# A change to a kernel

A Trainium2 kernel in Tile for eight cores. Each change is traced through the code before it is run; then its result is given, and at the end why.

## The inputs

From the reference program:

~~~python
D_MODEL = 1024
BATCH = 1
SEQ = 1024
DEPTH = 1
D_A = 2 * D_MODEL
CHUNK = 128
G_A = D_A // 128
N_HEADS_B = 8
HEAD_DIM_B = 128
D_B = N_HEADS_B * HEAD_DIM_B
PATTERNS = ((128, 1), (512, 4), (2048, 16))
N_SIDE = 64
BLK = 64
NEG = -1e30
EPS = 1e-6
SPLIT_WIDTHS = (D_A, D_A, D_A, D_B, D_B, D_B, D_B, D_MODEL, D_MODEL)
N_IN = sum(SPLIT_WIDTHS)
SPLIT_OFFS = tuple(int(o) for o in np.cumsum(SPLIT_WIDTHS)[:-1])
kernel_name = "hybrid_gmlp_dilated_attn_encoder"
_first_inputs = setup_float32
_narrow_inputs = setup_float32
_drawn_inputs = setup_float32
def setup_float32(seed: int = 0) -> dict:
    key = jax.random.key(0)
    ks = jax.random.split(key, 14)
    f32 = jnp.float32
    nrm = lambda k, shape, scale: jax.random.normal(k, shape, f32) * scale
    return {
        "x": jax.random.normal(ks[0], (BATCH, SEQ, D_MODEL), f32),
        "w_in": nrm(ks[1], (DEPTH, D_MODEL, N_IN), D_MODEL ** -0.5),
        "b_gate": nrm(ks[2], (DEPTH, 2 * D_MODEL), 0.02),
        "g_pre": 1.0 + nrm(ks[3], (DEPTH, D_MODEL), 0.02),
        "g_post": 1.0 + nrm(ks[4], (DEPTH, D_MODEL), 0.02),
        "sgu_ln_g": 1.0 + nrm(ks[5], (DEPTH, D_A), 0.02),
        "sgu_ln_b": nrm(ks[6], (DEPTH, D_A), 0.02),
        "w_spatial": nrm(ks[7], (DEPTH, G_A, CHUNK, CHUNK), CHUNK ** -0.5),
        "b_spatial": 1.0 + nrm(ks[8], (DEPTH, G_A, CHUNK), 0.1),
        "w_proj_a": nrm(ks[9], (DEPTH, D_A, D_MODEL), D_A ** -0.5),
        "w_proj_b": nrm(ks[10], (DEPTH, D_B, D_MODEL), D_B ** -0.5),
        "w_out": nrm(ks[11], (DEPTH, D_MODEL, D_MODEL), D_MODEL ** -0.5),
    }
def setup_float32(seed=0):
    import zlib
    import numpy as np
    out = dict(_first_inputs(seed))
    spreads = {}
    factors = {}
    for name, (base, spread) in spreads.items():
        noise = np.random.default_rng([zlib.crc32(name.encode()), seed]).standard_normal(out[name].shape)
        drawn = base * np.exp(spread * noise) if base else spread * noise
        out[name] = __import__('jax').numpy.asarray(drawn.astype(out[name].dtype))
    for name, factor in factors.items():
        out[name] = (out[name] * factor).astype(out[name].dtype)
    return out
def setup_float32(seed=0):
    out = dict(_narrow_inputs(seed))
    wider = {'b_gate': 11.25, 'g_post': 4.57, 'sgu_ln_g': 6.56, 'sgu_ln_b': 6.38}
    for name, times in wider.items():
        mean = out[name].mean()
        out[name] = (mean + times * (out[name] - mean)).astype(out[name].dtype)
    return out
def setup_float32(seed=0):
    import zlib
    import numpy as np
    out = dict(_drawn_inputs(seed))
    spreads = {}
    factors = {}
    for name, (base, spread) in spreads.items():
        noise = np.random.default_rng([zlib.crc32(name.encode()), seed]).standard_normal(out[name].shape)
        drawn = base * np.exp(spread * noise) if base else spread * noise
        out[name] = __import__('jax').numpy.asarray(drawn.astype(out[name].dtype))
    for name, factor in factors.items():
        out[name] = (out[name] * factor).astype(out[name].dtype)
    return out
def setup_inputs():
    return {k: jnp.asarray(v).astype(jnp.bfloat16) for k, v in setup_float32(0).items()}
~~~

## The kernel

This version passes the check below.

~~~python
import numpy as np
import concourse.bass as bass
from concourse import mybir
from concourse.kernels.custom_comms.operand import DstId, remote_transfer
from concourse.libnrt import (
    PhysicalAddress,
    get_dma_mask_from_physical,
    logical_to_physical_core_id,
)
from concourse.kernels.custom_comms.mesh import (
    tile_mesh_allgather_device,
    tile_mesh_alltoall_device,
)
BF = mybir.dt.bfloat16
F32 = mybir.dt.float32
AF = mybir.ActivationFunctionType
OP = mybir.AluOpType
GROUPS = [list(range(8))]
D, S, NH = 1024, 1024, 8
DA = 2048
EPS = 1e-6
NTB = 480
TW = 3 * 256 + NTB
ET = mybir.EngineType
def input_shard_spec():
    a8 = ("core_a", "core_b", "hbm")
    return {
        "x": (None, a8, None),
        "b_gate": (None, a8),
        "sgu_ln_g": (None, a8),
        "sgu_ln_b": (None, a8),
        "w_spatial": (None, a8, None, None),
        "b_spatial": (None, a8, None),
    }
def bias_tables():
    row = np.arange(128)
    tq = (4 * (row % 32) + row // 32)[:, None]
    w = np.arange(256)[None, :]
    d = np.abs(w - 64 - tq)
    n = np.abs(np.arange(NTB)[None, :] - 224 - (row % 32)[:, None])
    cnt = (n <= 64).astype(np.float64) + (n % 4 == 0)
    out = np.empty((NH, 128, TW), np.float32)
    for h in range(NH):
        slope = 2.0 ** (-8.0 * (h + 1) / NH)
        for v, ok in enumerate((w >= 64, w >= 0, w < 192)):
            out[h, :, 256 * v:256 * (v + 1)] = np.where((d <= 64) & ok, -slope * d, -1e30)
        out[h, :, 768:] = np.where(cnt > 0, -slope * 4 * n + np.log(np.maximum(cnt, 1)), -1e30)
    return out
def rank0_route(arm):
    rank = arm.logical % 8
    dst = logical_to_physical_core_id(arm.logical - rank, arm.node_id_4, trn_type="TRN2")
    pa = PhysicalAddress.from_phys(dst)
    return rank, pa.rid, pa.pnc, get_dma_mask_from_physical(arm.pa.phys, dst)
def kernel(tc, ins, outs):
    nc = tc.nc
    V, A, P, T, SP = nc.vector, nc.scalar, nc.gpsimd, nc.tensor, nc.sync
    x = ins["x"][0]
    w_in = ins["w_in"][0]
    out = outs[0][0]
    tabs = nc.inline_tensor(bias_tables(), name="attn_bias")
    pairs = nc.inline_tensor(np.tile(np.eye(32, dtype=np.float32) / D, (4, 4)), name="pairs")
    pid = nc.partition_id()
    with (
        tc.sbuf_pool(name="c", bufs=1) as c,
        tc.sbuf_pool(name="w2", bufs=2) as w2,
        tc.sbuf_pool(name="w3", bufs=3) as w3,
        tc.psum_pool(name="mm", bufs=4) as pm,
        tc.psum_pool(name="ps", bufs=4) as pss,
        tc.manual_schedule(engines={ET.PE, ET.Activation, ET.DVE, ET.SP}),
    ):
        xs = [c.tile([128, 512], BF, name=f"xs{i}") for i in range(2)]
        SP.dma_start(xs[0][:], x[:, 0:512])
        A.dma_start(xs[1][:], x[:, 512:1024])
        g8 = c.tile([8, 128], BF, name="g8")
        SP.dma_start(g8[:], ins["g_pre"][0].rearrange("(k p) -> k p", k=8))
        A.preload_act_table_set("natural_log_exp_and_others")
        wi = w_in.rearrange("(k p) n -> p k n", p=128)
        def wload(name, off, width, **kw):
            t = c.tile([128, 8, width], BF, name=name, **kw)
            SP.dma_start(t[:], wi[:, :, bass.ds(pid * width + off, width)])
            return t
        w_u = wload("w_u", 0, 256)
        wpa, wpbs, wos = [], [], []
        def late(lst, name, tag, shape, src, hook=False):
            t = c.tile(shape, BF, name=name, tag=tag)
            if hook:
                V.memset(t[:, 0, 0:1], 0.0)
            SP.dma_start(t[:], src)
            lst.append(t)
        def ld_pa(i):
            late(wpa, f"wpa{i}", f"wpa{i}", [128, 4, 1024],
                 ins["w_proj_a"][0].rearrange("(k p) n -> p k n", p=128)[:, 4 * i:4 * i + 4, :], i == 0)
        def ld_pb(i):
            late(wpbs, f"wpb{i}", f"wpb{i}", [128, 2, 1024],
                 ins["w_proj_b"][0].rearrange("(k p) n -> p k n", p=128)[:, 2 * i:2 * i + 2, :])
        def ld_o():
            t = c.tile([128, 8, 1024], BF, name="wo", tag="xTr")
            for i in range(2):
                ks = slice(4 * i, 4 * i + 4)
                SP.dma_start(t[:, ks], ins["w_out"][0].rearrange("(k p) n -> p k n", p=128)[:, ks, :])
                wos.append(t[:, ks])
        ones = c.tile([128, 128], F32, name="ones")
        V.memset(ones[:], 1.0)
        idb = c.tile([128, 128], BF, name="idb")
        P.affine_select(idb[:], ones[:], [[-1, 128]], OP.is_equal, 0.0, base=0, channel_multiplier=1)
        zero = c.tile([128, 512], BF, name="zero")
        V.memset(zero[:], 0.0)
        eps4 = c.tile([128, 1], F32, name="eps4")
        V.memset(eps4[:], 4 * EPS)
        pw = pm.tile([128, 512], F32, name="mm")
        def warm(n):
            for i in range(n):
                T.matmul(pw[:], zero[:, 0:128], zero[:], start=True, stop=True)
        warm(3)
        xt = c.tile([128, 8, 8, 8, 16], BF, name="xt", tag="xall")
        xTr = c.tile([128, 8, 1024], BF, name="xTr", tag="xTr")
        xTw = c.tile([128, 8, 1088], BF, name="xT")
        xT = xTw[:, :, 0:1024]
        vg = c.tile([128, 8, 256], BF, name="vg")
        vb = c.tile([128, 8, 128], BF, name="vb")
        st = c.tile([128, 8, 2], F32, name="st")
        ss = c.tile([128, 3], F32, name="ss")
        junk = c.tile([128, 1024], BF, name="junk", tag="ya")
        A.activation(junk[:, 0:512], xs[0][:], AF.Square, scale=D ** -0.5, accum_out=ss[:, 0:1])
        V.tensor_tensor_reduce(junk[:, 512:1024], xs[1][:], xs[1][:], 1.0 / D, EPS, OP.mult, OP.add, ss[:, 1:2])
        pt = pss.tile([128, 8, 128], BF, name="big")
        for k in range(4):
            T.transpose(pt[:, k, :], xs[0][:, 128 * k:128 * (k + 1)], idb[:])
        pg = pss.tile([128, 8], BF, name="big")
        T.transpose(pg[:], g8[:], idb[0:8, 0:8])
        gcol = c.tile([128, 8], BF, name="gcol")
        V.tensor_copy(gcol[:], pg[:])
        for k in range(4):
            T.transpose(pt[:, 4 + k, :], xs[1][:, 128 * k:128 * (k + 1)], idb[:])
        A.activation(ss[:, 2:3], ss[:, 0:1], AF.Ln, bias=ss[:, 1:2])
        A.activation(ss[:, 2:3], ss[:, 2:3], AF.Exp, scale=-0.5)
        xrs = []
        dgr = c.tile([128, 128], F32, name="dgr")
        for o, n in ((0, 1), (1, 1), (2, 2), (4, 4)):
            xr = c.tile([128, n, 8, 16], BF, name=f"xr{o}")
            V.tensor_tensor(
                xr[:].rearrange("p i k t -> p k i t"),
                pt[:, :, 16 * o:16 * (o + n)].rearrange("p k (i t) -> p k i t", t=16),
                gcol[:].unsqueeze(2).unsqueeze(3).broadcast_to([128, 8, n, 16]), OP.mult,
            )
            xrs += [xr[:, i] for i in range(n)]
            if o == 2:
                V.tensor_scalar(dgr[:], idb[:], ss[:, 2:3], None, OP.mult)
        warm(3)
        pr_ = pss.tile([128, 128], F32, name="big")
        T.matmul(pr_[:], ones[:], dgr[:], start=True, stop=True)
        rrow = c.tile([128, 128], F32, name="rrow")
        A.copy(rrow[:], pr_[:])
        A.preload_act_table_set("gelu_apprx_tanh_and_others")
        warm(1)
        rall = c.tile([128, 8, 128], F32, name="rall", tag="f4")
        rc = c.tile([128, 8, 1], F32, name="rc")
        sends = [(xt[:, i], xt[:, i].rearrange("p r k t -> p r (k t)"), xrs[i].rearrange("p k t -> p (k t)")) for i in range(8)]
        sends[6:6] = [(rall[:], rall[:], rrow[:])]
        sends[8:8] = [(rc[:], rc[:], ss[:, 2:3])]
        with tc.collective(replica_groups=GROUPS, shared_outs=[xt[:], rall[:], rc[:]], sems=len(sends)) as cc:
            incs = [
                cc.remote_dma_broadcast_einops(dst, src, remote_sem=cc.sems[i], repeat="R p f -> S p R f")
                for i, (_, dst, src) in enumerate(sends)
            ]
            for i, (got, _, _) in enumerate(sends):
                cc.wait_inc(cc.sems[i], incs[i], acquire=[got])
        def spread(i):
            V.tensor_copy(xTr[:].rearrange("p k (r i t) -> p i r k t", r=8, i=8)[:, i], xt[:, i])
        def scale(eng, b):
            ts = slice(128 * b, 128 * (b + 1))
            eng.tensor_tensor(xTw[:, :, ts], xTr[:, :, ts], rall[:, b, :].unsqueeze(1).broadcast_to([128, 8, 128]), OP.mult)
        for i in range(5):
            spread(i)
        w_va = c.tile([128, 8, 256], BF, name="w_va")
        V.memset(w_va[:, 0, 0:1], 0.0)
        for ks in (slice(0, 4), slice(4, 8)):
            SP.dma_start(w_va[:, ks, :], wi[:, ks, bass.ds(pid * 256 + DA, 256)])
        w_qk = c.tile([128, 2, 8, 128], BF, name="w_qk")
        w_vz = c.tile([128, 2, 8, 128], BF, name="w_vz")
        w_q, w_k, w_vb, w_zb = w_qk[:, 0], w_qk[:, 1], w_vz[:, 0], w_vz[:, 1]
        def hload(t, o):
            SP.dma_start(t, wi[:, :, bass.ds(pid * 128 + 3 * DA + 1024 * o, 128)])
        hload(w_k, 1)
        hload(w_q, 0)
        hload(w_vb, 2)
        bias = c.tile([128, TW], F32, name="bias")
        SP.dma_start(bias[:], tabs[bass.ds(pid, 1), :, :].rearrange("o p x -> (o p) x"))
        w_z = wload("w_z", 2 * DA, 256)
        hload(w_zb, 3)
        w_g = wload("w_g", 3 * DA + 4 * 1024, 256)
        ws = c.tile([128, 2, 128], BF, name="ws")
        SP.dma_start(ws[:], ins["w_spatial"][0].rearrange("g p q -> p g q"))
        bs = c.tile([128, 2, 128], BF, name="bs")
        SP.dma_start(bs[:], ins["b_spatial"][0:1, :, :].broadcast_to([128, 2, 128]))
        lng = c.tile([128, 256], BF, name="lng")
        SP.dma_start(lng[:], ins["sgu_ln_g"][0:1, :].broadcast_to([128, 256]))
        lnb = c.tile([128, 256], BF, name="lnb")
        SP.dma_start(lnb[:], ins["sgu_ln_b"][0:1, :].broadcast_to([128, 256]))
        bg = c.tile([128, 2], BF, name="bg")
        SP.dma_start(bg[:], ins["b_gate"][0].rearrange("(m p) -> p m", p=128), allow_slow_non_contiguous=True)
        gpost = c.tile([128, 256], BF, name="gpost")
        xown = c.tile([128, 4, 256], BF, name="xown")
        xo = x.rearrange("(c p) f -> p c f", c=4)
        for d in range(4):
            SP.dma_start(gpost[32 * d:32 * (d + 1), :], ins["g_post"][0:1, 256 * d:256 * (d + 1)].broadcast_to([32, 256]))
            SP.dma_start(xown[32 * d:32 * (d + 1), :, :], xo[:, :, 256 * d:256 * (d + 1)])
        pm2 = c.tile([128, 128], F32, name="pm2")
        SP.dma_start(pm2[:], pairs[:, :])
        uz = c.tile([128, 2, 1024], BF, name="uz")
        zb = c.tile([128, 1024], BF, name="zb")
        for h in range(2):
            pu = [pm.tile([128, 4, 128], F32, name="mm") for m in range(2)]
            for q in range(4):
                i = 4 * h + q
                for m in range(2):
                    for k in range(8):
                        T.matmul(pu[m][:, q, :], w_u[:, k, 128 * m:128 * (m + 1)], xt[:, i, :, k, :],
                                 start=(q + k == 0), stop=(k == 7), skip_group_check=True)
            for m in range(2):
                um = w2.tile([128, 4, 8, 16], F32, name="um", tag="sb")
                V.tensor_tensor(
                    um[:], pu[m][:].rearrange("p i (r t) -> p i r t", t=16),
                    rall[:].rearrange("p r (i t) -> p i r t", i=8)[:, 4 * h:4 * h + 4], OP.mult,
                )
                A.activation(
                    uz[:, m, :].rearrange("p (r i t) -> p i r t", r=8, i=8)[:, 4 * h:4 * h + 4], um[:], AF.Gelu_apprx_tanh,
                )
            if h == 0:
                for i in range(5, 8):
                    spread(i)
        for b in range(5):
            scale(V, b)
        for b in range(5, 8):
            scale(P, b)
        V.tensor_copy(xTw[:, :, 1024:1088], xTw[:, :, 0:64])
        for i in range(4):
            pv = pm.tile([128, 2, 256], F32, name="mm")
            for q, ks in ((0, 0), (1, 0), (0, 4), (1, 4)):
                b = 2 * i + q
                for k in range(ks, ks + 4):
                    T.matmul(pv[:, q, :], xTr[:, k, 128 * b:128 * (b + 1)], w_va[:, k, :],
                             start=(q + k == 0), stop=(k == 7), skip_group_check=True)
            for b in (2 * i, 2 * i + 1):
                A.activation(vg[:, b, :], pv[:, b % 2, :], AF.Gelu_apprx_tanh, scale=rc[:, b, :])
                s6 = w2.tile([128, 6], F32, name="s6")
                V.bn_stats(s6[:], vg[:, b, :])
                V.bn_aggr(st[:, b, :], s6[:])
        bgh = c.tile([128, 2], F32, name="bgh")
        P.tensor_scalar(bgh[:], bg[:], 0.5, None, OP.mult)
        m2 = c.tile([128, 8], F32, name="m2")
        V.tensor_tensor(m2[:], st[:, :, 0], st[:, :, 0], OP.mult)
        V.tensor_tensor(st[:, :, 1], st[:, :, 1], m2[:], OP.add)
        sta = c.tile([128, 8, 16], F32, name="sta")
        tile_mesh_allgather_device(
            tc, sta[:], st[:].rearrange("p b s -> p (b s)"), "R p f -> S p R f", replica_groups=GROUPS
        )
        for i in range(4):
            ld_pa(i)
        def proj(w, m, h):
            p = pm.tile([128, 512], F32, name="mm")
            for k in range(8):
                T.matmul(p[:], w[:, k, 128 * m:128 * (m + 1)], xT[:, k, 512 * h:512 * (h + 1)], start=(k == 0), stop=(k == 7))
            return p
        qT = c.tile([128, 8, 4, 32], BF, name="qT")
        kT = c.tile([128, 1152], BF, name="kT")
        kc = c.tile([128, 4, 256], BF, name="kc")
        V.memset(kT[:, 0:64], 0.0)
        V.memset(kT[:, 1088:1152], 0.0)
        for h in range(2):
            p = proj(w_k, 0, h)
            A.copy(kT[:, 64 + 512 * h:64 + 512 * (h + 1)], p[:])
            V.tensor_copy(kc[:, :, 128 * h:128 * (h + 1)], p[:].rearrange("e (n r) -> e r n", r=4))
        for h in range(2):
            p = proj(w_q, 0, h)
            A.mul(qT[:, 4 * h:4 * h + 4, :, :], p[:].rearrange("e (b n r) -> e b r n", b=4, r=4), 128 ** -0.5)
        wsT = c.tile([128, 2, 128], BF, name="wsT")
        for g in range(2):
            p = pss.tile([128, 128], BF, name="big")
            T.transpose(p[:], ws[:, g, :], idb[:])
            A.mul(wsT[:, g, :], p[:], 0.5)
        V.tensor_scalar(bs[:], bs[:], 0.5, None, OP.mult)
        sum2 = c.tile([128, 16], F32, name="sum2")
        V.tensor_reduce(sum2[:], sta[:].rearrange("p r f -> p f r"), axis=mybir.AxisListType.X, op=OP.add)
        V.tensor_scalar(sum2[:], sum2[:], 0.125, None, OP.mult)
        mv = sum2[:].rearrange("p (b s) -> p b s", s=2)
        var = c.tile([128, 8], F32, name="var")
        V.tensor_tensor(var[:], mv[:, :, 0], mv[:, :, 0], OP.mult)
        V.tensor_tensor(var[:], mv[:, :, 1], var[:], OP.subtract)
        V.tensor_scalar(var[:], var[:], 0.0, EPS, OP.max, OP.add)
        rstd = c.tile([128, 8], F32, name="rstd")
        A.preload_act_table_set("natural_log_exp_and_others")
        A.activation(rstd[:], var[:], AF.Ln)
        A.activation(rstd[:], rstd[:], AF.Exp, scale=-0.5)
        for b in range(8):
            P.tensor_scalar(vg[:, b, :], vg[:, b, :], mv[:, b, 0:1], rstd[:, b:b + 1], OP.subtract, OP.mult)
        P.tensor_tensor(vg[:], vg[:], lng[:].unsqueeze(1).broadcast_to([128, 8, 256]), OP.mult)
        P.tensor_tensor(vg[:], vg[:], lnb[:].unsqueeze(1).broadcast_to([128, 8, 256]), OP.add)
        A.preload_act_table_set("exp_and_others")
        PT = c.tile([128, 8, 4, 128], BF, name="PT", tag="xall")
        vbc = c.tile([128, 2, 4, 128], BF, name="vbc")
        vd = nc.dram_tensor("vd", [1024, 128], BF)
        mns, prs, ls, pss_ = {}, {}, {}, {}
        def scores(b0):
            bs4 = range(b0, b0 + 4)
            for b in bs4:
                pss_[b] = pss.tile([128, 512], F32, name="big")
                T.matmul(pss_[b][:, 0:256], qT[:, b, :, :].rearrange("e r n -> e (r n)"), kT[:, 128 * b:128 * b + 256],
                         start=True, stop=True, skip_group_check=True)
            for b in bs4:
                for r in range(4):
                    T.matmul(pss_[b][32 * r:32 * (r + 1), 256:512], qT[:, b, r, :], kc[:, r, :],
                             start=True, stop=True, skip_group_check=True, tile_position=(0, 32 * r))
        def smax(b):
            ps = pss_[b]
            sb = w2.tile([128, 512], F32, name="sb", tag="sb")
            mx = w2.tile([128, 2], F32, name="mx")
            v = 256 * (0 if b == 0 else 2 if b == 7 else 1)
            o = 768 + 224 - 32 * b
            V.tensor_tensor_reduce(sb[:, 0:256], ps[:, 0:256], bias[:, v:v + 256], -1.0, 3e38, OP.add, OP.min, mx[:, 0:1])
            V.tensor_tensor_reduce(sb[:, 256:512], ps[:, 256:512], bias[:, o:o + 256], -1.0, mx[:, 0:1], OP.add, OP.min, mx[:, 1:2])
            pr = prs[b] = w3.tile([128, 512], BF, name="pr")
            ls[b] = w3.tile([128, 1], F32, name="l")
            A.activation(pr[:], sb[:], AF.Exp, bias=mx[:, 1:2], scale=-1.0, accum_out=ls[b][:])
        dgs = {}
        def snorm(b):
            rl = w2.tile([128, 1], F32, name="rl")
            V.reciprocal(rl[:], ls[b][:])
            dgs[b] = w3.tile([128, 128], BF, name="dg")
            V.tensor_scalar(dgs[b][:], idb[:], rl[:], None, OP.mult)
        def ptrans(b):
            pt = pm.tile([128, 4, 128], F32, name="mm")
            for i in range(4):
                T.matmul(pt[:, i, :], prs[b][:, 128 * i:128 * (i + 1)], dgs[b][:], start=True, stop=True, skip_group_check=True)
            A.copy(PT[:, b, :, :], pt[:])
        def vb_half(h):
            p = pm.tile([128, 4, 128], F32, name="mm")
            for q in range(4):
                i = 4 * h + q
                for k in range(8):
                    kw = dict(start=(q + k == 0), stop=(k == 7), skip_group_check=True)
                    T.matmul(p[:, q, :], xTw[:, k, 64 + 128 * i:192 + 128 * i], w_vb[:, k, :], **kw)
            V.tensor_copy(vb[:, 4 * h:4 * h + 4, :], p[:])
        def z_step(m, h):
            hs = slice(512 * h, 512 * (h + 1))
            p = proj(w_z, m, h)
            th = w2.tile([128, 512], BF, name="th")
            A.activation(th[:], p[:], AF.Tanh, scale=0.5)
            def rest():
                zs = w2.tile([128, 512], BF, name="zs")
                V.scalar_tensor_tensor(zs[:], th[:], 1.0, p[:], OP.add, OP.mult)
                V.tensor_tensor(uz[:, m, hs], uz[:, m, hs], zs[:], OP.mult)
            return rest
        def zb_step(h):
            p = proj(w_zb, 0, h)
            th = w2.tile([128, 512], BF, name="th")
            A.activation(th[:], p[:], AF.Tanh, scale=0.5)
            return lambda: V.scalar_tensor_tensor(zb[:, 512 * h:512 * (h + 1)], th[:], 1.0, p[:], OP.add, OP.mult)
        gl = c.tile([128, 8, 2, 128], BF, name="gl")
        gate8 = c.tile([128, 8, 2, 128], BF, name="gate8")
        gate = gate8[:].rearrange("p r i t -> p (r i) t")
        def g_step(i):
            m, h = i // 2, i % 2
            p = proj(w_g, m, h)
            A.activation(gl[:, 4 * h:4 * h + 4, m, :], p[:].rearrange("p (b t) -> p b t", b=4), AF.Tanh,
                         bias=bgh[:, m:m + 1], scale=0.5)
        ya = c.tile([128, 8, 2, 128], BF, name="ya")
        yaT = c.tile([128, 8, 2, 128], BF, name="yaT")
        def sgu(g):
            if True:
                for h in range(2):
                    p = pss.tile([128, 4, 128], F32, name="big")
                    for q in range(4):
                        b = 4 * h + q
                        T.matmul(p[:, q, :], vg[:, b, 128 * g:128 * (g + 1)], wsT[:, g, :],
                                 start=(q == 0), stop=(q == 3), skip_group_check=True)
                    sg = w2.tile([128, 4, 128], BF, name="sg")
                    V.tensor_tensor(sg[:], p[:], bs[:, g, :].unsqueeze(1).broadcast_to([128, 4, 128]), OP.add)
                    V.tensor_tensor(
                        ya[:, 4 * h:4 * h + 4, g, :], sg[:],
                        uz[:, g, 512 * h:512 * (h + 1)].rearrange("p (b t) -> p b t", b=4), OP.mult,
                    )
            if g == 1:
              tile_mesh_alltoall_device(
                tc, yaT[:].rearrange("p r i t -> p r (i t)"), ya[:].rearrange("p r i t -> p r (i t)"), replica_groups=GROUPS
            )
        fill = [lambda: z_step(0, 0), lambda: z_step(0, 1), lambda: z_step(1, 0), lambda: z_step(1, 1),
                lambda: zb_step(0), lambda: zb_step(1), lambda: g_step(0), lambda: g_step(1)]
        vb_half(0)
        scores(0)
        smax(0)
        smax(1)
        snorm(0)
        vb_half(1)
        SP.dma_start(vd[64:960, :].rearrange("(i p) e -> p i e", p=128), vb[:, 0:7, :])
        SP.dma_start(vd[960:1024, :], vb[0:64, 7, :])
        SP.dma_start(vd[0:64, :], vb[64:128, 7, :])
        for i in range(2):
            SP.dma_start(vbc[:, i, :, :], vd[512 * i:512 * (i + 1), :].rearrange("(p r) e -> p r e", r=4))
        for i in range(4):
            ld_pb(i)
        rest = None
        for b in range(8):
            if b < 7:
                snorm(b + 1)
            if b < 6:
                smax(b + 2)
            if rest:
                rest()
            rest = fill[b]()
            ptrans(b)
            if b == 1:
                scores(4)
            if b == 7:
                ld_o()
            if b == 5:
                sgu(0)
            if b == 6:
                sgu(1)
        g_step(2)
        yb = c.tile([128, 1024], BF, name="yb")
        for h in range(2):
            p = pm.tile([128, 4, 4, 32], F32, name="mm")
            for q in range(4):
                b = 4 * h + q
                for i in range(2):
                    T.matmul(p[:, q, :, :].rearrange("e r n -> e (r n)"), vb[:, (b - 1 + i) % 8, :], PT[:, b, i, :],
                             start=(q + i == 0), stop=False, skip_group_check=True)
            for r in range(4):
                for i in range(2):
                    T.matmul(p[:, :, r, :], vbc[:, i, r, :], PT[:, 4 * h:4 * h + 4, 2 + i, 32 * r:32 * (r + 1)],
                             start=False, stop=(r + i == 4), skip_group_check=True)
            for q in range(4):
                b = 4 * h + q
                tok = lambda t: t[:, 128 * b:128 * (b + 1)].rearrange("e (n r) -> e r n", r=4)
                V.scalar_tensor_tensor(tok(yb), p[:, q, :, :], 0.5, tok(zb), OP.mult, OP.mult)
        ybT = c.tile([128, 8, 128], BF, name="ybT")
        tile_mesh_alltoall_device(
            tc, ybT[:], yb[:].rearrange("p (r t) -> p r t", r=8), replica_groups=GROUPS
        )
        mT = c.tile([128, 8, 128], BF, name="mT")
        ta = c.tile([128, 2, 8, 64], F32, name="ta", tag="f4")
        fin = c.tile([128, 4, 256], BF, name="fin")
        yg = c.tile([128, 4, 256], F32, name="yg", tag="uz")
        junk3 = c.tile([128, 256], BF, name="junk3", tag="ya")
        s2 = c.tile([128, 4], F32, name="s2")
        sq = c.tile([128, 4], F32, name="sq")
        po = {}
        def pa(ch, mid=None):
            ts = slice(64 * ch, 64 * (ch + 1))
            psA = pm.tile([128, 8, 64], F32, name="mm")
            for m in range(8):
                if m == 4 and mid:
                    mid()
                for k in range(16):
                    T.matmul(psA[:, m, :], wpa[k // 4][:, k % 4, 128 * m:128 * (m + 1)], yaT[:, k // 2, k % 2, ts],
                             start=(k == 0), stop=(k == 15))
            V.scalar_tensor_tensor(ta[:, ch, :, :], gate[:, 0:8, ts], 1.0, psA[:], OP.add, OP.mult)
        def pb(ch):
            ts = slice(64 * ch, 64 * (ch + 1))
            for h in range(2):
                psB = pss.tile([128, 4, 64], F32, name="big")
                q = slice(4 * h, 4 * h + 4)
                for m in range(4):
                    o = 128 * (4 * h + m)
                    for k in range(8):
                        T.matmul(psB[:, m, :], wpbs[k // 2][:, k % 2, o:o + 128], ybT[:, k, ts], start=(k == 0), stop=(k == 7))
                for t0, n in ((64 * ch, 64),) if ch == 0 or h == 0 else ((64, 32), (96, 32)):
                    tt = slice(t0, t0 + n)
                    pt_ = slice(t0 - 64 * ch, t0 - 64 * ch + n)
                    tb = w2.tile([128, 4, n], F32, name=f"tb{n}")
                    V.scalar_tensor_tensor(tb[:], gate[:, 8 + 4 * h:12 + 4 * h, tt], 1.0, psB[:, :, pt_], OP.add, OP.mult)
                    V.tensor_tensor(mT[:, q, tt], ta[:, ch, q, pt_], tb[:], OP.add)
        def wo_part(ch, k0, k1):
            if k0 == 0:
                po[ch] = pss.tile([128, 256], F32, name="big")
            for k in range(k0, k1):
                for q in range(4):
                    T.matmul(po[ch][32 * q:32 * (q + 1), :], mT[:, k, 32 * ch:32 * (ch + 1)],
                             wos[k // 4][:, k % 4, 256 * q:256 * (q + 1)], start=(k == 0), stop=(k == 7),
                             tile_position=(0, 32 * q), skip_group_check=True)
            if k1 == 8:
                A.activation(junk3[:], po[ch][:], AF.Square, accum_out=s2[:, ch:ch + 1])
                V.tensor_tensor(yg[:, ch, :], po[ch][:], gpost[:], OP.mult)
        pqs = {}
        def norm_pe(ch):
            pqs[ch] = pm.tile([128, 1], F32, name="mm")
            for q in range(4):
                T.matmul(pqs[ch][32 * q:32 * (q + 1), :], pm2[:, 32 * q:32 * (q + 1)], s2[:, ch:ch + 1],
                         start=True, stop=True, tile_position=(0, 32 * q), skip_group_check=True)
        def norm(ch):
            A.activation(sq[:, ch:ch + 1], pqs[ch][:], AF.Ln, bias=eps4[:])
            A.activation(sq[:, ch:ch + 1], sq[:, ch:ch + 1], AF.Exp, scale=-0.5)
            V.scalar_tensor_tensor(fin[:, ch, :], yg[:, ch, :], sq[:, ch:ch + 1], xown[:, ch, :], OP.mult, OP.add)
        g_step(3)
        tile_mesh_alltoall_device(
            tc, gate8[:].rearrange("p r i t -> p r (i t)"), gl[:].rearrange("p r i t -> p r (i t)"), replica_groups=GROUPS
        )
        pa(0)
        A.preload_act_table_set("natural_log_exp_and_others")
        pb(0)
        def wo_first():
            wo_part(0, 0, 8)
            wo_part(1, 0, 8)
        pa(1, wo_first)
        for ch in (0, 1):
            norm_pe(ch)
            norm(ch)
        pb(1)
        wo_part(2, 0, 4)
        wo_part(3, 0, 2)
        wo_part(2, 4, 8)
        wo_part(3, 2, 7)
        norm_pe(2)
        norm(2)
        wo_part(3, 7, 8)
        norm_pe(3)
        norm(3)
        allo = c.tile([128, 4, 2, 1024], BF, name="allo", tag="xall")
        with tc.collective(replica_groups=GROUPS, shared_outs=[allo[:]], sems=4) as cc:
            for arm in tc.SwitchCoreId([ET.Pool], n=256):
                rank, rid, pnc, mask = rank0_route(arm)
                if rank == 0:
                    cc.wait_entry_barrier(synchronizes=[allo[:]])
                    total = sum(
                        bin(get_dma_mask_from_physical(
                            logical_to_physical_core_id(arm.logical + r, arm.node_id_4, trn_type="TRN2"), arm.pa.phys
                        )).count("1")
                        for r in range(1, 8)
                    )
                    for ch in range(4):
                        cc.wait_inc(cc.sems[ch], total, acquire=[allo[:, ch]])
                else:
                    for ch in range(4):
                        engines = [e for e in range(16) if mask >> e & 1]
                        a, b = rank // 4, rank % 4
                        cc.remote_dma_fused([
                            remote_transfer(
                                dst_ids=[DstId(rid=rid, pnc=pnc)], dma_engine_mask=sum(1 << e for e in engines[q::4]),
                                remote_sem=cc.sems[ch].sem, src=fin[32 * q:32 * (q + 1), ch, :],
                                dst=allo[32 * b:32 * (b + 1), ch, a, 256 * q:256 * (q + 1)],
                            )
                            for q in range(4)
                        ])
        oview = out.rearrange("(a b c p) f -> c a b p f", a=2, b=4, c=4)
        fview = out[0:128, :].rearrange("(c p) (q f) -> c q p f", c=4, q=4)
        with tc.If(pid == 0):
            for c0 in (0, 2):
                for ch in (c0, c0 + 1):
                    SP.dma_start(fview[ch], fin[:, ch, :])
                for ch in (c0, c0 + 1):
                    SP.dma_start(oview[ch, 0, 1:], allo[32:, ch, 0, :])
                    SP.dma_start(oview[ch, 1], allo[:, ch, 1, :])
~~~

## The check

Each version is built for the chip and then run in the instruction-level simulator with its race detector on. The run must end, and the outputs must be finite and agree with the reference within bounds. A version can fail by a data race, a semaphore race, a deadlock, NaN or inf, wrong values, a read of memory that it has not written, or a refusal by the build. The simulator fills memory that was never written with NaN and refuses most reads of bytes that still belong to an earlier tile. Tile gives a tile its slot at its first write; tiles of one tag take their slots in the order in which the code first writes them, while other ready work may be reordered; a deadlock over slots is found when the kernel is built.

## Change 1, to the kernel above

~~~diff
--- before.py
+++ after.py
@@ -79,7 +79,10 @@
             t = c.tile([128, 8, width], BF, name=name, **kw)
             SP.dma_start(t[:], wi[:, :, bass.ds(pid * width + off, width)])
             return t
-        w_u = wload("w_u", 0, 256)
+        w_u = c.tile([128, 8, 256], BF, name="w_u")
+        def ld_u(eng, k0, k1):
+            eng.dma_start(w_u[:, k0:k1, :], wi[:, k0:k1, bass.ds(pid * 256, 256)])
+        ld_u(SP, 0, 5)
         wpa, wpbs, wos = [], [], []
         def late(lst, name, tag, shape, src, hook=False):
             t = c.tile(shape, BF, name=name, tag=tag)
@@ -134,8 +137,10 @@
             T.transpose(pt[:, 4 + k, :], xs[1][:, 128 * k:128 * (k + 1)], idb[:])
         A.activation(ss[:, 2:3], ss[:, 0:1], AF.Ln, bias=ss[:, 1:2])
         A.activation(ss[:, 2:3], ss[:, 2:3], AF.Exp, scale=-0.5)
+        ld_u(A, 5, 8)
+        dgr = c.tile([128, 128], F32, name="dgr")
+        A.mul(dgr[:], idb[:], ss[:, 2:3])
         xrs = []
-        dgr = c.tile([128, 128], F32, name="dgr")
         for o, n in ((0, 1), (1, 1), (2, 2), (4, 4)):
             xr = c.tile([128, n, 8, 16], BF, name=f"xr{o}")
             V.tensor_tensor(
@@ -144,20 +149,22 @@
                 gcol[:].unsqueeze(2).unsqueeze(3).broadcast_to([128, 8, n, 16]), OP.mult,
             )
             xrs += [xr[:, i] for i in range(n)]
-            if o == 2:
-                V.tensor_scalar(dgr[:], idb[:], ss[:, 2:3], None, OP.mult)
         warm(3)
         pr_ = pss.tile([128, 128], F32, name="big")
         T.matmul(pr_[:], ones[:], dgr[:], start=True, stop=True)
+        pu = {(h, m): pm.tile([128, 4, 128], F32, name="mm") for h in range(2) for m in range(2)}
         rrow = c.tile([128, 128], F32, name="rrow")
         A.copy(rrow[:], pr_[:])
         A.preload_act_table_set("gelu_apprx_tanh_and_others")
-        warm(1)
         rall = c.tile([128, 8, 128], F32, name="rall", tag="f4")
         rc = c.tile([128, 8, 1], F32, name="rc")
         sends = [(xt[:, i], xt[:, i].rearrange("p r k t -> p r (k t)"), xrs[i].rearrange("p k t -> p (k t)")) for i in range(8)]
-        sends[6:6] = [(rall[:], rall[:], rrow[:])]
-        sends[8:8] = [(rc[:], rc[:], ss[:, 2:3])]
+        sends += [(rc[:], rc[:], ss[:, 2:3]), (rall[:], rall[:], rrow[:])]
+        def u_part(xi, i, m, ks):
+            h, q = divmod(i, 4)
+            for k in ks:
+                T.matmul(pu[h, m][:, q, :], w_u[:, k, 128 * m:128 * (m + 1)], xi[:, :, k, :],
+                         start=(q + k == 0), stop=(k == 7), skip_group_check=True)
         with tc.collective(replica_groups=GROUPS, shared_outs=[xt[:], rall[:], rc[:]], sems=len(sends)) as cc:
             incs = [
                 cc.remote_dma_broadcast_einops(dst, src, remote_sem=cc.sems[i], repeat="R p f -> S p R f")
@@ -174,7 +181,7 @@
             spread(i)
         w_va = c.tile([128, 8, 256], BF, name="w_va")
         V.memset(w_va[:, 0, 0:1], 0.0)
-        for ks in (slice(0, 4), slice(4, 8)):
+        for ks in (slice(0, 2), slice(2, 4), slice(4, 8)):
             SP.dma_start(w_va[:, ks, :], wi[:, ks, bass.ds(pid * 256 + DA, 256)])
         w_qk = c.tile([128, 2, 8, 128], BF, name="w_qk")
         w_vz = c.tile([128, 2, 8, 128], BF, name="w_vz")
@@ -207,42 +214,48 @@
             SP.dma_start(xown[32 * d:32 * (d + 1), :, :], xo[:, :, 256 * d:256 * (d + 1)])
         pm2 = c.tile([128, 128], F32, name="pm2")
         SP.dma_start(pm2[:], pairs[:, :])
+        for i in range(5, 8):
+            spread(i)
         uz = c.tile([128, 2, 1024], BF, name="uz")
         zb = c.tile([128, 1024], BF, name="zb")
+        for i in (0, 1):
+            for m in range(2):
+                u_part(xt[:, i], i, m, range(5))
+        for i in (0, 1):
+            for m in range(2):
+                u_part(xt[:, i], i, m, range(5, 8))
+        for i in range(2, 8):
+            for m in range(2):
+                u_part(xt[:, i], i, m, range(8))
         for h in range(2):
-            pu = [pm.tile([128, 4, 128], F32, name="mm") for m in range(2)]
-            for q in range(4):
-                i = 4 * h + q
-                for m in range(2):
-                    for k in range(8):
-                        T.matmul(pu[m][:, q, :], w_u[:, k, 128 * m:128 * (m + 1)], xt[:, i, :, k, :],
-                                 start=(q + k == 0), stop=(k == 7), skip_group_check=True)
             for m in range(2):
                 um = w2.tile([128, 4, 8, 16], F32, name="um", tag="sb")
                 V.tensor_tensor(
-                    um[:], pu[m][:].rearrange("p i (r t) -> p i r t", t=16),
+                    um[:], pu[h, m][:].rearrange("p i (r t) -> p i r t", t=16),
                     rall[:].rearrange("p r (i t) -> p i r t", i=8)[:, 4 * h:4 * h + 4], OP.mult,
                 )
                 A.activation(
                     uz[:, m, :].rearrange("p (r i t) -> p i r t", r=8, i=8)[:, 4 * h:4 * h + 4], um[:], AF.Gelu_apprx_tanh,
                 )
-            if h == 0:
-                for i in range(5, 8):
-                    spread(i)
-        for b in range(5):
+        for b in range(4):
             scale(V, b)
-        for b in range(5, 8):
+        for b in range(4, 8):
             scale(P, b)
         V.tensor_copy(xTw[:, :, 1024:1088], xTw[:, :, 0:64])
+        pv = [pss.tile([128, 2, 256], F32, name="big") for i in range(4)]
+        def va_part(b, ks):
+            i, q = divmod(b, 2)
+            for k in ks:
+                T.matmul(pv[i][:, q, :], xTr[:, k, 128 * b:128 * (b + 1)], w_va[:, k, :],
+                         start=(q + k == 0), stop=(k == 7), skip_group_check=True)
+        for k in (0, 2):
+            for b in range(8):
+                va_part(b, (k, k + 1))
         for i in range(4):
-            pv = pm.tile([128, 2, 256], F32, name="mm")
-            for q, ks in ((0, 0), (1, 0), (0, 4), (1, 4)):
-                b = 2 * i + q
-                for k in range(ks, ks + 4):
-                    T.matmul(pv[:, q, :], xTr[:, k, 128 * b:128 * (b + 1)], w_va[:, k, :],
-                             start=(q + k == 0), stop=(k == 7), skip_group_check=True)
             for b in (2 * i, 2 * i + 1):
-                A.activation(vg[:, b, :], pv[:, b % 2, :], AF.Gelu_apprx_tanh, scale=rc[:, b, :])
+                va_part(b, range(4, 8))
+            for b in (2 * i, 2 * i + 1):
+                A.activation(vg[:, b, :], pv[i][:, b % 2, :], AF.Gelu_apprx_tanh, scale=rc[:, b, :])
                 s6 = w2.tile([128, 6], F32, name="s6")
                 V.bn_stats(s6[:], vg[:, b, :])
                 V.bn_aggr(st[:, b, :], s6[:])
~~~

### Trace

1. The diff in order.
 - `w_u` becomes one tile filled by `ld_u(SP, 0, 5)` and, later on the ScalarE queue, `ld_u(A, 5, 8)`.
 - `dgr` moves from a VectorE `tensor_scalar` inside the `xrs` loop to `A.mul(dgr[:], idb[:], ss[:, 2:3])` before it.
 - `pu` becomes a dict of four PSUM tiles of tag "mm", created after the `pr_` matmul; `warm(1)` goes.
 - `sends` is reordered: eight `xt`, then `rc`, then `rall`; `u_part` is defined.
 - `w_va` loads in three pieces instead of two.
 - `spread(5..7)` moves before the u matmuls, which run in three passes.
 - `scale` splits 4 VectorE / 4 GpSimd instead of 5 / 3.
 - `pv` becomes four tiles of tag "big" in `pss` instead of "mm" in `pm`; its matmuls run k 0–1 and 2–3 over all b, then 4–7 per pair.

2. Does `w_u` get every byte before use? The old call was `wload("w_u", 0, 256)`, so the column start was `pid * 256 + 0`, width 256. The new one reads `wi[:, k0:k1, bass.ds(pid * 256, 256)]` into `w_u[:, k0:k1, :]`: k 0–4, then k 5–7, so 8 slabs with no gap or overlap. The first write, on SP, takes the only slot. The matmuls with k in `range(5)` depend on the first DMA and those in `range(5, 8)` on the second; Tile tracks both. ScalarE may issue DMAs (`A.dma_start(xs[1][:], ...)` is one). A `pid` offset on the ScalarE queue is new. `pid` is `nc.partition_id()` with no engine named, and `pid == 0` also steers `tc.If`; how it is materialised per engine is not printed, and nothing printed ties it to SP. Small residue only.

3. Is `A.mul` with a `[128, 1]` pointer legal? Output is fp32 SBUF, input bf16 SBUF, scale fp32 per partition. The Trainium skill's ScalarE page says the scale may be an immediate or a `[128,1]` per-partition pointer, and that copy-like functions are in every table set, so the active `natural_log_exp_and_others` serves. `A.activation(vg..., scale=rc[:, b, :])` uses the same operand form. `ss[:, 2:3]` is written by the Exp two ScalarE instructions earlier; that same-engine read needs a wait and Tile emits it from the overlap. `idb` comes from `P.affine_select`, much earlier. The value is the diagonal of ss, as before.

4. Can ScalarE and TensorE now block each other around `pr_`? ScalarE order: Ln, Exp, the DMA issue, mul into `dgr`, copy of `pr_`, table preload. TensorE order: transposes, `warm(3)`, `pr_` matmul. `pr_` waits for `dgr`, which precedes the copy on ScalarE. Ln waits for `ss[:, 1:2]` from VectorE, which precedes `gcol` there; `gcol` waits for the `pg` transpose, itself waiting only on g8 and idb. No cycle.

5. The send list. It still has 10 entries: `sends += [(rc...), (rall...)]`; `sems=len(sends)` is 10, and each index i pairs `cc.sems[i]` with `incs[i]` in both loops, so every wait counts its own transfer. `acquire=[got]` follows the entry: indices 0–7 for `xt[:, i]`, 8 for `rc`, 9 for `rall`. Could a core's sends wait on a receive? The last send needs `rrow`, hence `pr_`, hence `dgr`; none depends on received data, so every core finishes sending. `ss[:, 2:3]` and `rrow` are not rewritten after the sends. Closed.

6. PSUM tag "mm", 4 slots of one bank. `pw` is written first, slot 0. `u_part` first writes: i=0, m=0 gives pu[0,0] (slot 1); m=1 gives pu[0,1] (slot 2); i=4 gives pu[1,0] (slot 3) and pu[1,1], which needs a fifth tile. Is slot 0 free? The last use of `pw` is now the second `warm(3)`, since `warm(1)` is gone, and it precedes `u_part` on TensorE. So slot 0 is given back. The next "mm" tile is the first `proj(w_k, 0, 0)`, which needs pu[0,0] released by the VectorE `um`. That `um` waits for `rall` and the matmuls i=0..3, all earlier than proj. The third `um` needs slot "sb" back from the first Gelu, which is ahead of anything needing `proj` on ScalarE. No deadlock.

7. Accumulation bits in pu. For i=0, m=0: k=0 has `q + k == 0`, clearing the bank; k=1..4 add. i=1, q=1, k=0: no start, bits clear over columns 128–255, so overwrite; k=1..4 add. Second pass, i=0, k=5..7: bits over columns 0–127 are still set, because no later start hit this bank, so they add; likewise i=1. Middle trip i=3, q=3: k=0 overwrites fresh columns. i=4 is h=1, q=0 and starts its own bank. Last i=7, q=3, k=7 ends pu[1,m]. The m=1 bank is separate. Each column block receives k=0..7 exactly once. The operand `xi[:, :, k, :]` on `xt[:, i]` is 8 × 16 = 128 columns, matching `pu[h, m][:, q, :]`.

8. Ordering for `spread`. VectorE runs spread 0–4, the `w_va` memset, spread 5–7, then `um`. Each spread waits only on its `xt[:, i]` receive, so moving 5–7 before `um` costs no cycle. `xTr` is complete after spread 7; `va_part` and `scale` read it later. `w_va` slices 0:2, 2:4, 4:8 cover 8; only the first overlaps the memset, and it is ordered behind it.

9. `scale` covers b 0–3 on VectorE and 4–7 on GpSimd, all 8 blocks of `xTw`. Block 4 joins blocks 5–7 with identical operand forms, all SBUF, legal for GpSimd. The tail copy reads columns 0–63, block 0, written by VectorE. The `proj` calls together wait for both engines: h=0 reads blocks 0–3 from VectorE, h=1 blocks 4–7 from GpSimd. `rall` of tag "f4" yields to `ta` only after the readers end.

10. PSUM tag "big", 4 slots. First-write order: pt, pg, pr_, pv[0], pv[1], pv[2], pv[3], then the `wsT` tiles, then scores. pv[0] takes the fourth slot; pv[1..3] take those of pt, pg and pr_. Are they released? pt by the four `xr` products, pg by `gcol`, pr_ by the `rrow` copy; all feed the sends and none waits on pv. The `wsT` transposes need pv[0] and pv[1] back from the Gelus, which precede the `wsT` muls on ScalarE. No cycle. `[128, 2, 256]` fp32 is 2048 bytes, one bank.

11. Bits in pv. b=0, k=0 starts pv[0]; k=1 adds; b=1, q=1, k=0 overwrites columns 256–511; k=1 adds. Is there a second start, with q+k == 0 again? Only b even, k=0, once per bank. The k=2,3 pass adds, and so does k=4..7. pv[3] repeats this with b=6, 7. Does ScalarE read a bank TensorE is writing? Both `va_part(b, range(4, 8))` of the pair precede the two Gelus, and TensorE then moves to another bank; Tile orders same-bank pairs between engines. `rc` is acquired at index 8 before the Gelu reads it.

12. Weighing. No count, bank or operand disagrees with the code. The riskiest new access is the split accumulation of pu and pv across interleaved columns, closed by `start=(q + k == 0)` firing once per bank ahead of every other write there. Second is the fifth "mm" tile, closed by the removal of `warm(1)`. The residue is the builder's handling of `pid` on ScalarE and the pointer in `A.mul`. The forecast is a pass.

Verdict before the run: it passes the check (chance of passing: 87 in 100).

### Result

The version passed the check.

## Why change 1 passed

A near version read memory that it had not written, or went out of bounds:

~~~text
concourse.bass_interp.WorkerFailure: Worker process crashed during simulation: 1 (exit code 1), 3 (exit code 1), 4 (exit code 1), 5 (exit code 1), 7 (exit code 1), 8 (exit code 1)
Worker 1 raised RuntimeError: Attempt to read data for sbuf tensor rrow_184 (id: 28) accessed memory that's uninitialized
(The other workers' errors are in this exception's `raised`, and on stderr.)
~~~

From that version to this one:

~~~diff
--- before.py
+++ after.py
@@ -139,6 +139,7 @@
         A.activation(ss[:, 2:3], ss[:, 2:3], AF.Exp, scale=-0.5)
         ld_u(A, 5, 8)
+        dgr = c.tile([128, 128], F32, name="dgr")
+        A.mul(dgr[:], idb[:], ss[:, 2:3])
         xrs = []
-        dgr = c.tile([128, 128], F32, name="dgr")
         for o, n in ((0, 1), (1, 1), (2, 2), (4, 4)):
             xr = c.tile([128, n, 8, 16], BF, name=f"xr{o}")
@@ -149,11 +150,11 @@
             )
             xrs += [xr[:, i] for i in range(n)]
-            if o == 2:
-                V.tensor_scalar(dgr[:], idb[:], ss[:, 2:3], None, OP.mult)
         warm(3)
-        T.matmul(pw[:, 0:256], zero[:, 0:128], zero[:, 0:256], start=True, stop=True)
         pr_ = pss.tile([128, 128], F32, name="big")
+        T.matmul(pr_[:], ones[:], dgr[:], start=True, stop=True)
         pu = {(h, m): pm.tile([128, 4, 128], F32, name="mm") for h in range(2) for m in range(2)}
         rrow = c.tile([128, 128], F32, name="rrow")
+        A.copy(rrow[:], pr_[:])
+        A.preload_act_table_set("gelu_apprx_tanh_and_others")
         rall = c.tile([128, 8, 128], F32, name="rall", tag="f4")
         rc = c.tile([128, 8, 1], F32, name="rc")
@@ -221,7 +222,4 @@
             for m in range(2):
                 u_part(xt[:, i], i, m, range(5))
-        T.matmul(pr_[:], ones[:], dgr[:], start=True, stop=True)
-        A.copy(rrow[:], pr_[:])
-        A.preload_act_table_set("gelu_apprx_tanh_and_others")
         for i in (0, 1):
             for m in range(2):
~~~

The place where the near version broke is the `rrow` broadcast. `sends += [(rc[:], rc[:], ss[:, 2:3]), (rall[:], rall[:], rrow[:])]` makes `rrow` the source of the last send, traced inside `tc.collective`. Here `T.matmul(pr_[:], ones[:], dgr[:], start=True, stop=True)` and `A.copy(rrow[:], pr_[:])` both stand above that block, so the send has a writer to depend on.

In the near version the matmul, the copy and the table preload stood far below, between the first u pass and the rest. Tile takes dependencies from accesses already traced, so the send had no earlier write of `rrow` to wait for. The run says so: `sbuf tensor rrow_184` "accessed memory that's uninitialized". No other differing line writes `rrow`.

The split accumulation is also sound. In each bank of `pu` and `pv`, `start=(q + k == 0)` fires once, before any other write there. By the Trainium skill's PSUM page a later matmul without `first_mm` overwrites columns whose bits are clear and adds where they are set, so resuming q=0 at k=5 adds. The fifth "mm" tile gets a slot because `pw` is last used in the second `warm(3)`, ahead of every u matmul.

The trace in hindsight. The forecast was right. Step 5 decided it, with "The last send needs `rrow`, hence `pr_`, hence `dgr`", but it asked only about a cycle and did not say that the copy must be traced above the send. Step 5 also says that "every wait counts its own transfer"; `cc.wait_inc` by default only declares a count, and this core's later reads and writes of the `acquire=` buffers wait for it, so the conclusion stands. Step 12 is wrong on one point: the fifth "mm" tile is not "closed by the removal of `warm(1)`". That call also stood above every `u_part` call, so `pw` would have given its slot back in time with it kept. The pass settles the doubts in steps 2 and 12 for the simulator: `pid` on the ScalarE queue and the pointer in `A.mul`; no run on a chip is shown.

To carry over. When sends are reordered or a producer is moved around a collective, check that the code writes each send's source above the send; a writer traced below gives it nothing to wait for.
